# A change to a kernel

A Trainium2 kernel in raw Bass. Each change is traced through the code before it is run; then its result is given, and at the end why.

## The inputs

From the reference program:

~~~python
D_MODEL = 1024
BATCH = 1
SEQ = 2048
DEPTH = 1
D_MIX = D_MODEL
D_CONV = D_MIX // 2
D_REC = D_MIX - D_CONV
CONV_WIDTH = 31
REC_EXPAND = 128
REC_HEADS = D_REC // REC_EXPAND
REC_DK = REC_EXPAND
REC_DV = D_REC // REC_HEADS
CHUNK = 64
D_IN = 2 * D_CONV + 4 * D_REC
IN_SPLITS = (D_CONV, 2 * D_CONV, 2 * D_CONV + D_REC, 2 * D_CONV + 2 * D_REC, 2 * D_CONV + 3 * D_REC)
N_GROUPS = 4
EXPERTS_PER_GROUP = 8
N_EXPERTS = N_GROUPS * EXPERTS_PER_GROUP
TOP_K = 2
D_EXPERT = D_MODEL // 4
EXPERT_BLOCK = 128
EPS = 1e-6
kernel_name = "hybrid_conv_hgrn2_hmoe_adaln"
_drawn_inputs = setup_inputs
def setup_inputs(seed: int = 0) -> dict:
    key = jax.random.key(seed)
    ks = jax.random.split(key, 24)
    nrm = jax.random.normal
    f32 = jnp.float32
    L, D = DEPTH, D_MODEL
    return {
        "x": nrm(ks[0], (BATCH, SEQ, D), f32),
        "c": nrm(ks[1], (BATCH, D), f32),
        "w_ada": nrm(ks[2], (L, D, 6 * D), f32) * (0.5 * D ** -0.5),
        "b_ada": nrm(ks[3], (L, 6 * D), f32) * 0.01,
        "g_pre_mix": 1.0 + 0.01 * nrm(ks[4], (L, D), f32),
        "g_post_mix": 1.0 + 0.01 * nrm(ks[5], (L, D), f32),
        "w_in": nrm(ks[6], (L, D, D_IN), f32) * D ** -0.5,
        "dw_kernel": nrm(ks[7], (L, CONV_WIDTH, D_CONV), f32) * CONV_WIDTH ** -0.5,
        "dw_bias": nrm(ks[8], (L, D_CONV), f32) * 0.01,
        "conv_ln_gain": 1.0 + 0.01 * nrm(ks[9], (L, D_CONV), f32),
        "conv_ln_bias": nrm(ks[10], (L, D_CONV), f32) * 0.01,
        "lb_logits": nrm(ks[11], (L + 1, D_REC), f32) * 0.1,
        "rec_norm_gain": 1.0 + 0.01 * nrm(ks[12], (L, REC_DV), f32),
        "w_out": nrm(ks[13], (L, D_MIX, D), f32) * D_MIX ** -0.5,
        "g_pre_ffn": 1.0 + 0.01 * nrm(ks[14], (L, D), f32),
        "g_post_ffn": 1.0 + 0.01 * nrm(ks[15], (L, D), f32),
        "w_router_group": nrm(ks[16], (L, D, N_GROUPS), f32) * D ** -0.5,
        "b_router_group": nrm(ks[17], (L, N_GROUPS), f32) * 0.01,
        "w_router_expert": nrm(ks[18], (L, D, N_EXPERTS), f32) * D ** -0.5,
        "b_router_expert": nrm(ks[19], (L, N_EXPERTS), f32) * 0.01,
        "w_gate": nrm(ks[20], (L, N_EXPERTS, D, D_EXPERT), f32) * D ** -0.5,
        "w_up": nrm(ks[21], (L, N_EXPERTS, D, D_EXPERT), f32) * D ** -0.5,
        "w_down": nrm(ks[22], (L, N_EXPERTS, D_EXPERT, D), f32) * D_EXPERT ** -0.5,
    }
def setup_inputs(seed=0):
    import zlib
    import numpy as np
    out = dict(_drawn_inputs(seed))
    spreads = {}
    factors = {'g_post_mix': 3.306,
     'dw_bias': 2.996,
     'conv_ln_gain': 3.862,
     'conv_ln_bias': 3.623,
     'lb_logits': 3.434,
     'rec_norm_gain': 3.389,
     'g_post_ffn': 8.0,
     'b_router_expert': 2.958}
    for name, (base, spread) in spreads.items():
        noise = np.random.default_rng([zlib.crc32(name.encode()), seed]).standard_normal(out[name].shape)
        drawn = base * np.exp(spread * noise) if base else spread * noise
        out[name] = __import__('jax').numpy.asarray(drawn.astype(out[name].dtype))
    for name, factor in factors.items():
        out[name] = (out[name] * factor).astype(out[name].dtype)
    return out
~~~

## The kernel

This version passes the check below. Parts that the changes do not touch are left out, as marked.

~~~python
import concourse.bass as bass
from concourse import mybir
from contextlib import ExitStack
F32 = mybir.dt.float32
F32R = mybir.dt.float32r
I32 = mybir.dt.int32
U32 = mybir.dt.uint32
BF16 = mybir.dt.bfloat16
ALU = mybir.AluOpType
ACT = mybir.ActivationFunctionType
AX = mybir.AxisListType
P = 128
D = 1024
KD = D // P
SEQ = 2048
DC = 512
NCH = DC // P
NH = 4
CW = 31
# ... lines 20 to 22 left out
NT = T // P
CH = 64
NTILES = SEQ // P
NG, NEG = 4, 8
NE = NG * NEG
FE = 256
NR = NG + NE
# ... lines 30 to 34 left out
VEC = {}
# ... lines 36 to 39 left out
    VEC[_name] = (_at, _at + _n)
    _at += _n
NVEC = _at
def wait(eng, sem, value):
    if isinstance(value, int) and value <= 0:
        return
    eng.wait_ge(sem, value)
def wait_apart(eng, sem, value, passed):
    eng.wait_ge(sem, value)
    eng.sem_inc(passed, 1)
class Chain:
    def __init__(self, eng, sem, base=0):
        self.eng, self.sem, self.base, self.n = eng, sem, base, 0
    def step(self, ins):
        ins.then_inc(self.sem, 1)
        self.n += 1
    def sync(self):
        wait(self.eng, self.sem, self.base + self.n)
    def link(self, ins):
        self.step(ins)
        self.sync()
def mixer_phase(nc, ap, c):
    with ExitStack() as ctx:
        sb = lambda n, s, d=F32: ctx.enter_context(nc.sbuf_tensor(n, s, d))
        def sem(n):
            c.mixer_sems.append(ctx.enter_context(nc.semaphore(n)))
            return c.mixer_sems[-1]
# ... lines 67 to 76 left out
        xt = win[:, 2].rearrange("p (a n) -> p a n", a=2)
        yt = tiles[:, 1].rearrange("p (a n) -> p a n", a=2)
# ... lines 79 to 87 left out
        yT = sb("yT", [P, 2, KD, P])
# ... lines 89 to 93 left out
        scr = sb("scr", [P, D])
        tmp = sb("tmp", [P, 512])
        decay = sb("decay", [P, NH, T // CH])
        sums = sb("sums", [P, 48])
        early = c.logits[:].rearrange("p t n -> p (t n)")
        cond = c.cols[:, VEC["c"][0]:VEC["c"][1]]
        mod, lbt = early[:, KD:7 * KD], early[:, 7 * KD:7 * KD + 4 * NCH].rearrange("p (a n) -> p a n", a=4)
        bank = [ctx.enter_context(nc.psum_tensor(f"bank{i}", [P, 512], F32)) for i in range(4)]
        pS = ctx.enter_context(nc.psum_tensor("pS", [P, 512], F32))
        pO = ctx.enter_context(nc.psum_tensor("pO", [P, 512], F32))
        bank += [pS, pO]
        pD = ctx.enter_context(nc.psum_tensor("pD", [P, 512], F32))
        pT = ctx.enter_context(nc.psum_tensor("pT", [P, 512], F32))
        vec_in, mask_step, turned, cols_ready, cond_ready = (
            sem(n) for n in ("vec_in", "mask_step", "turned", "cols_ready", "cond_ready"))
        lb_in = sem("lb_in")
        ada_in = [sem(f"ada_in{i}") for i in range(4)] + [sem(f"ada_late_in{i}") for i in range(3)]
# ... lines 111 to 117 stand in the diff
        x_landed = lambda t, i: (x_in[i], 16) if t == 0 else (x_in[i % 2], 16 + 32 * (t - 1) + 16 * (i // 2 + 1))
        win_in = [sem(f"win_in{i}") for i in range(NSLOT)]
# ... lines 120 to 137 left out
        o_squared, o_ms, o_rstd, o_gated = sem("o_squared"), sem("o_ms"), sem("o_rstd"), sem("o_gated")
        oT_psum, yT_rec, yT_conv = sem("oT_psum"), sem("yT_rec"), sem("yT_conv")
# ... lines 140 to 146 stand in the diff
        NPIECE = 12
        GATE, Q, FG, VI, GG = DC, 2 * DC, 3 * DC, 4 * DC, 5 * DC
        PIECES = [((j * P, P), (GATE + j * P, P)) for j in range(NCH)]
# ... lines 150 to 153 left out
        ada_slot = [wo[:, 0:4], wo[:, 4:8]] + [heads_buf[:, 2 * i:2 * i + 2].rearrange("p a (b n) -> p (a b) n", n=D) for i in range(2)]
        ada_slot.append(win[:, 0:2].rearrange("p a (b n) -> p (a b) n", n=D))
# ... lines 156 to 172 stand in the diff
        tile_no = lambda t, w: t * NT - 2 + w
        def present(kind, at, t):
            if kind in TILE_WORK:
                return at[0] >= (2 if t == 0 else 0) and (t < NB or at[0] < 2)
# ... lines 177 to 212 left out
        def _(sp):
            def load_x(t, i):
                wait(sp, proj_ready, t * AU)
# ... lines 216 to 218 left out
            def load_piece(t, j):
                wait(sp, proj_ready, t * AU + 2 * (j - NSLOT) + 2)
                if j == 2:
                    sp.wait_ge(xT_ready, (t + 1) * 2 * NT if t > 0 else 4)
                at = 0
# ... lines 224 to 229 stand in the diff
                for half in range(2):
                    load_ada(sp, 2 * m + half)
# ... lines 232 to 241 left out
            sp.wait_ge(proj_ready, NB * AU)
            load_ada(sp, 10)
# ... lines 244 to 250 stand in the diff
            def load_residual(t, w):
                pool.dma_start(xres[:, w % 2], x_d[tile_no(t, w) * P:tile_no(t, w) * P + P, :]).then_inc(res_in[w % 2], 16)
            def clear_y(g):
                pool.dma_start(ap["y"][g * P:(g + 1) * P, :].rearrange("p (a n) -> p a n", n=64),
                               c.zeros[:].unsqueeze(1).to_broadcast([P, D // 64, 64])).then_inc(y_cleared, 16)
            def store(t, ws):
# ... lines 257 to 264 left out
                for w in ws:
                    g = tile_no(t, w)
                    rows = slice(g * P, (g + 1) * P)
                    pool.wait_ge(x1_ready, g + 1)
                    pool.dma_start(x1_d[rows, :], yt[:, w % 2]).then_inc(x1_stored[w % 2], 16)
                    pool.wait_ge(xn_ready, g + 1)
                    pool.dma_start(xn_d[rows, :], xres[:, w % 2]).then_inc(xn_stored[w % 2], 16)
# ... lines 272 to 275 left out
                    if w + 2 in ws:
                        pool.wait_ge(rT_ready, 2 * g + 2)
# ... lines 278 to 291 stand in the diff
            ch.step(nc.gpsimd.memset(c.causal[0:CH, CH:P], 0.0))
            ch.step(nc.gpsimd.memset(c.restart[:].rearrange("p (n k) -> p n k", k=CH)[:, :, 0:1], 0.0))
            ch.step(nc.gpsimd.memset(c.zeros[:], 0.0))
            ch.step(nc.gpsimd.iota(c.first8[:], [[1, NEG]], base=0, channel_multiplier=0, allow_small_or_imprecise_dtypes=True))
            ch.sync()
            assert ch.n == MASK_STEPS
            pool.dma_start(c.wroute[:, :, 0:NG], ap["w_router_group"][0].rearrange("(k p) n -> p k n", p=P),
                           allow_slow_non_contiguous=True).then_inc(route_in, 16)
            pool.dma_start(c.wroute[:, :, NG:NR],
                           ap["w_router_expert"][0].rearrange("(k p) n -> p k n", p=P)).then_inc(route_in, 16)
# ... lines 302 to 317 stand in the diff
            for s in x1_stored + xn_stored:
                pool.wait_ge(s, NB * 32)
# ... lines 320 to 326 stand in the diff
                    pe.wait_ge(*taken[n])
                taken[n] = reader((kind, i, half), t)
                return bank[n]
            def turn_in(t, i):
                pe.wait_ge(x_normed, t * NT + i + 1)
                for half in range(2):
                    out = take("T", i, half, t - 1)
                    for j in range(4):
# ... lines 335 to 378 stand in the diff
                pe.wait_ge(rest_ready, t * NPIECE + j + 1)
                if n == 0:
                    pe.wait_ge(hT_ready, (t + 1) * NT)
                out = take("A", n, 0, t)
                if j < 8:
                    cols = slice(half * P, (half + 1) * P)
                    for k in range(KD):
                        nc.tensor.matmul(out[:], high[:, k, cols], hT_high[:, k, :], start=(k == 0), stop=False)
                        nc.tensor.matmul(out[:], high[:, k, cols], hT_rest[:, k, :], start=False, stop=False)
                        last = nc.tensor.matmul(out[:], rest[:, k, cols], hT_high[:, k, :], start=False, stop=(k == KD - 1))
# ... lines 389 to 395 left out
                            last = nc.tensor.matmul(to, hT_rest[:, k, tok], high[:, k, :], start=False, stop=(k == KD - 1))
                last.then_inc(proj_ready, 1)
# ... lines 398 to 405 stand in the diff
                if half == 0:
# ... lines 407 to 410 left out
                for k in range(KD):
                    last = nc.tensor.matmul(out[:], yT[:, w % 2, k, :], wo[:, k, half * 512:(half + 1) * 512],
# ... lines 413 to 428 left out
            def mean(t):
                pe.wait_ge(conv_step, (t + 1) * CONV_STEPS)
                wait(pe, masked, t * NT)
# ... lines 432 to 434 left out
            def variance(t):
                wait(pe, o_saved, t * NT)
                for k in range(NCH):
                    pe.wait_ge(squared, t * NCH + k + 1)
                    last = nc.tensor.matmul(pO[:], c.ones[:], sq[:, k, :], start=(k == 0), stop=(k == NCH - 1))
                last.then_inc(var_ready, 1)
            def scores(t, i):
                tok = slice(i * P, (i + 1) * P)
                if i == 0:
                    pe.wait_ge(exp_used, (t + 1) * 3 * NH)
                    pe.wait_ge(centred, (t + 1) * NCH)
                    if t == 0:
                        pe.wait_ge(mod_ready, 1)
                    wait(pe, yT_rec, t * NT)
# ... lines 449 to 458 left out
            def state_sums(t, i):
# ... lines 460 to 464 left out
                for s, out in ((0, pD), (1, pT)):
                    rows = slice(s * CH, (s + 1) * CH)
# ... lines 467 to 470 left out
            def outputs(t, i):
# ... lines 472 to 481 left out
                for s in range(2):
                    at = i * P + s * CH
                    for h in range(NH):
                        last = nc.tensor.matmul(pO[s * CH:(s + 1) * CH, cols_of(h)], qd[:, h, at:at + CH],
                                                c.state[:, s, cols_of(h)], start=False, stop=(s == 1 and h == NH - 1),
                                                skip_group_check=True)
# ... lines 488 to 498 left out
            def gain_rows():
                for r in range(2):
                    pe.wait_ge(diag_ready, r + 1)
                    nc.tensor.matmul(bank[r][:], c.ones[:], diag[r], start=True, stop=True).then_inc(row_done, 1)
                pe.wait_ge(*taken[2])
# ... lines 504 to 510 left out
            def bias_rows():
                pe.wait_ge(*taken[3])
                pe.wait_ge(bias_ready, 1)
                nc.tensor.matmul(bank[3][:, 0:NR], c.ones[0:1, :], c.brow[0:1, :], start=True, stop=True).then_inc(row_done, 1)
# ... lines 515 to 530 left out
            def steps(t):
                for kind, *at in FIRST if t == 0 else TAIL if t == NB else FINAL if t == NB - 1 else MIDDLE:
                    if not present(kind, at, t):
                        continue
                    if kind == "T":
                        turn_in(t + 1, *at)
# ... lines 537 to 557 stand in the diff
                project(t)
                steps(t)
            steps(NB)
        @block.scalar
        def _(act):
            A = nc.scalar.activation
            logs = lambda: act.preload_act_table_set("natural_log_exp_and_others")
            def x_sums(t, i):
                ch = Chain(act, a_norm, t * 2 * NT + 2 * i)
                if i == 0:
                    wait(act, oT_psum, (t - 1) * NT)
                act.wait_ge(*x_landed(t, i))
                ch.link(A(ob[:].rearrange("p a n -> p (a n)"), xt_of(t, i), ACT.Square, accum_out=sums[:, i:i + 1]))
                ch.link(A(sums[:, i:i + 1], sums[:, i:i + 1], ACT.Ln, bias=c.epsc[:], scale=1.0 / D))
                A(sums[:, i:i + 1], sums[:, i:i + 1], ACT.Exp, scale=-0.5).then_inc(x_rstd, 1)
# ... lines 573 to 579 left out
            def high_input(t, i):
# ... lines 581 to 583 left out
                A(hT_high[:, :, tok], hT[:, :, tok], ACT.Copy).then_inc(hT_split, 1)
            def split_piece(t, j):
# ... lines 586 to 593 left out
                else:
                    wait(act, proj_ready, t * AU + 2 * (j - NSLOT) + 2)
                A(win_high[:, j % NSLOT], win[:, j % NSLOT], ACT.Copy).then_inc(high_ready, 1)
            def gates(t):
                for j in range(NCH):
                    act.wait_ge(proj_ready, t * AU + 2 * j + 2)
                    if j == 0:
                        wait(act, ln_normed, t * NCH)
                    A(u[:, j, HALO:], bank[(2 * j + 1) % 4][:], ACT.Sigmoid).then_inc(gate_sig, 1)
                    split_piece(t, j + 2)
                for h in range(NH):
                    n = 8 + 2 * h
                    act.wait_ge(proj_ready, t * AU + n + 1)
                    if h == 0:
                        wait(act, o_ready, t * NT)
                        wait(act, keT_psum, t * NT)
                    A(ke[:, h], bank[n % 4][:], ACT.Sigmoid).then_inc(q_parts, 1)
                    A(qd[:, h], bank[n % 4][:], ACT.Copy).then_inc(q_parts, 1)
                    act.wait_ge(proj_ready, t * AU + n + 2)
                    A(ki[:, h], bank[(n + 1) % 4][:], ACT.Sigmoid).then_inc(q_parts, 1)
                    split_piece(t, NCH + h + 2)
                for h in range(NH):
                    n = t * NH + h
                    act.wait_ge(q_parts, 3 * n + 3)
                    A(ki[:, h], ki[:, h], ACT.Identity, scale=c.oneless[:, h:h + 1], bias=c.lb[:, h:h + 1]).then_inc(forget_ready, 1)
                    act.wait_ge(forget_ready, n + 1)
                    act.wait_ge(q_gated, n + 1)
                    A(ke[:, h], ki[:, h], ACT.Identity, scale=-1.0, bias=c.ones[:, 0:1]).then_inc(ke_ready, 1)
                for j in range(2):
                    for half in range(2):
                        n = 16 + 2 * j + half
                        act.wait_ge(proj_ready, t * AU + n + 1)
# ... lines 626 to 632 stand in the diff
                        n = 20 + 2 * j + half
                        act.wait_ge(proj_ready, t * AU + n + 1)
                        if n == 20:
                            wait(act, o_gated, t * NT)
# ... lines 637 to 648 stand in the diff
            def head_exps(t, h):
                n = t * NH + h
# ... lines 651 to 653 left out
                A(scr[:, 0:T], ki[:, h], ACT.Exp).then_inc(exp_ready, 1)
                A(decay[:, h], ki[:, h, CH - 1::CH], ACT.Exp).then_inc(exp_ready, 1)
                A(scr[:, T:2 * T], ki[:, h], ACT.Exp, scale=-1.0).then_inc(exp_ready, 1)
            def end_exp(t, h):
                act.wait_ge(diff_ready, t * NH + h + 1)
                A(tmp[:], tmp[:], ACT.Exp).then_inc(end_ready, 1)
            def y_sums(t, w):
# ... lines 661 to 666 left out
                wait(act, x1_ready, g - 1)
                wait(act, logit_ready, g - 1)
# ... lines 669 to 675 left out
            def x1_sums(t, w):
# ... lines 677 to 680 left out
                for half in range(2):
                    cols = slice(half * 512, (half + 1) * 512)
                    ch.link(A(xres[:, w % 2, cols], yt[:, w % 2, cols], ACT.Square, accum_out=sums[:, 16 + half:17 + half]))
                ch.link(A(r, sums[:, 16:17], ACT.Identity, bias=sums[:, 17:18]))
                A(r, r, ACT.Ln, bias=c.epsc[:], scale=1.0 / D).then_inc(x1_rstd, 1)
                act.wait_ge(x1_rstd, 2 * g + 1)
                A(r, r, ACT.Exp, scale=-0.5).then_inc(x1_rstd, 1)
            def router_in(t, w):
                g = tile_no(t, w)
                act.wait_ge(x1_stored[w % 2], t * 32 + 16 * (w // 2))
                for half in range(2):
                    act.wait_ge(rT_ready, 2 * g + half + 1)
                    A(yt[:, w % 2, half * 512:(half + 1) * 512], place("r", w, half, t)[:], ACT.Copy).then_inc(rin_ready, 1)
            def squares(t, k):
                act.wait_ge(centred, t * NCH + k + 1)
                A(sq[:, k, :], cv[:, k], ACT.Square).then_inc(squared, 1)
            def variance(t):
                act.wait_ge(var_ready, t + 1)
                A(sq[:, 0, :], pO[:], ACT.Ln, bias=c.epsc[:], scale=1.0 / DC).then_inc(a_ln, 1)
                act.wait_ge(a_ln, 5 * t + 1)
                A(sq[:, 0, :], sq[:, 0, :], ACT.Exp, scale=-0.5).then_inc(ln_rstd, 1)
            def conv_gate(t):
                for k in range(NCH):
                    act.wait_ge(ln_normed, t * NCH + k + 1)
                    A(cv[:, k], cv[:, k], ACT.Silu, scale=col("conv_ln_gain", k), bias=col("conv_ln_bias", k)).then_inc(ln_out, 1)
                logs()
            def save_keys(t, i):
# ... lines 708 to 710 left out
                A(scr[:, (i % 2) * 512:(i % 2 + 1) * 512], pT[:], ACT.Copy).then_inc(keT_ready, 1)
            def square_outputs(t, i):
                act.wait_ge(o_saved, t * NT + i + 1)
                wait(act, o_ms, t * NT + i)
                A(tmp[:], ob[:, i % 2], ACT.Square).then_inc(o_squared, 1)
# ... lines 716 to 721 left out
            def save_turned(t, i):
                act.wait_ge(oT_psum, t * NT + i + 1)
                wait(act, y_ready, 2 * (t * NT + i) - 2)
# ... lines 725 to 742 left out
            FINAL = [("ln", 0), ("ln", 1), ("ln", 2), ("end", 0), ("exps", 0), ("sq", 0), ("sq", 1), ("sq", 2), ("sq", 3),
                     ("exps", 1), ("end", 1), ("ln", 3), ("exps", 2), ("end", 2), ("var",), ("ysum", 0), ("exps", 3),
                     ("end", 3), ("gate",), ("key", 0), ("x1sum", 0), ("ysum", 1), ("key", 1), ("rin", 0), ("osq", 0),
                     ("orstd", 0), ("x1sum", 1), ("key", 2), ("turned", 0), ("rin", 1), ("osq", 1), ("orstd", 1),
                     ("turned", 1), ("ysum", 2), ("x1sum", 2), ("osq", 2), ("key", 3), ("orstd", 2), ("ysum", 3),
                     ("rin", 2), ("x1sum", 3), ("osq", 3), ("orstd", 3), ("rin", 3), ("turned", 2), ("turned", 3)]
            TAIL = [("ysum", 0), ("x1sum", 0), ("ysum", 1), ("rin", 0), ("x1sum", 1), ("rin", 1)]
            def steps(t):
                for kind, *at in FIRST if t == 0 else TAIL if t == NB else FINAL if t == NB - 1 else MIDDLE:
                    if not present(kind, at, t):
                        continue
# ... lines 754 to 772 stand in the diff
                raw_input(0, i)
                high_input(0, i)
# ... lines 775 to 780 left out
        def _(dve):
            V = nc.vector
            def norm_in(t, i):
                dve.wait_ge(x_rstd, t * NT + i + 1)
                V.tensor_scalar(xt_of(t, i), xt_of(t, i), sums[:, i:i + 1], None, ALU.mult).then_inc(x_normed, 1)
            def ada_sums(m, halves=(0, 1)):
                if m in (2, 5):
                    dve.wait_ge(proj_ready, AU if m == 2 else NB * AU)
                for half in halves:
                    p = 2 * m + half
                    dve.wait_ge(*ada_load(p))
                    for k in range(4):
                        w, factor = ada_slot[slot_of(p)][:, k], cond[:, 4 * half + k:4 * half + k + 1]
                        if half == 0 and k == 0:
                            ins = V.tensor_scalar(ada_acc[m], w, factor, None, ALU.mult)
                        else:
                            mod_chain.sync()
                            ins = V.scalar_tensor_tensor(out=ada_acc[m], in0=w, scalar=factor, in1=ada_acc[m],
                                                         op0=ALU.mult, op1=ALU.add)
                        mod_chain.step(ins)
                    mod_chain.sync()
                    dve.sem_inc(ada_summed, 1)
# ... lines 803 to 818 left out
            def conv(t):
                ch = Chain(dve, conv_step, t * CONV_STEPS)
                done = {}
                def gated(j):
                    dve.wait_ge(gate_sig, t * NCH + j + 1)
                    V.tensor_tensor(u[:, j, HALO:], bank[(2 * j) % 4][:], u[:, j, HALO:], ALU.mult).then_inc(u_ready, 1)
                def taps(pair, w0, w1):
                    for w in range(w0, w1):
                        for j in pair:
                            if w == 0:
                                dve.wait_ge(u_ready, t * NCH + j + 1)
                                wait(dve, yT_conv, t * NT)
# ... lines 831 to 833 left out
                            else:
                                dve.wait_ge(conv_step, done[j])
                                ins = V.scalar_tensor_tensor(out=cv[:, j], in0=u[:, j, w:w + T], scalar=tap, in1=cv[:, j],
                                                             op0=ALU.mult, op1=ALU.add)
                            ch.step(ins)
                            done[j] = ch.base + ch.n
                wait(dve, ln_normed, t * NCH)
                for k in range(NCH):
                    src = c.zeros[:, 0:HALO] if t == 0 else halo[:, k]
                    ch.step(V.tensor_copy(u[:, k, 0:HALO], src))
# ... lines 844 to 847 left out
                rest_of_piece(t, 3)
                taps((0, 1), 0, 5)
# ... lines 850 to 857 stand in the diff
                rest_of_piece(t, 5)
                taps((0, 1), 13, 19)
# ... lines 860 to 862 left out
                taps((0, 1), 25, CW)
# ... lines 864 to 892 left out
            def decayed(t, h):
# ... lines 894 to 896 left out
                V.tensor_tensor(qd[:, h], qd[:, h], scr[:, 0:T], ALU.mult).then_inc(exp_used, 1)
                dve.wait_ge(exp_ready, 3 * n + 3)
                dve.wait_ge(diff_ready, n + 1)
                V.tensor_tensor(ki[:, h], ke[:, h], scr[:, T:2 * T], ALU.mult).then_inc(exp_used, 1)
                dve.wait_ge(end_ready, n + 1)
                dve.wait_ge(exp_used, 3 * n + 2)
                V.tensor_tensor(ke[:, h], ke[:, h], tmp[:], ALU.mult).then_inc(exp_used, 1)
            def y_norm(t, w):
                g = tile_no(t, w)
                dve.wait_ge(y_rstd, g + 1)
                wait(dve, x1_stored[w % 2], 16 * (2 * t - 1 + w // 2))
                for half in range(2):
                    cols = slice(half * 512, (half + 1) * 512)
# ... lines 910 to 914 left out
                V.tensor_tensor(yt[:, w % 2], yt[:, w % 2], xres[:, w % 2], ALU.add).then_inc(x1_ready, 1)
            def x1_norm(t, w):
                dve.wait_ge(x1_rstd, 2 * tile_no(t, w) + 2)
                V.tensor_scalar(xres[:, w % 2], yt[:, w % 2], sums[:, 14 + w % 2:15 + w % 2], None, ALU.mult).then_inc(xn_ready, 1)
            def save_logits(t, w):
                g = tile_no(t, w)
                dve.wait_ge(logit_ready, g + 1)
                V.tensor_tensor(c.logits[:, g, :],
                                place("l", w, 0, t)[:, 0:NR], c.brow[:], ALU.add).then_inc(logit_saved, 1)
# ... lines 924 to 1019 left out
            cols = lambda n: c.cols[:, VEC[n][0]:VEC[n][1]]
            m_of = lambda i: mod[:, i * KD:(i + 1) * KD]
            b_ada_of = lambda i: c.cols[:, VEC["b_ada"][0] + i * KD:VEC["b_ada"][0] + (i + 1) * KD]
            def modulation():
                dve.wait_ge(ada_cols_done, 5)
# ... lines 1025 to 1036 left out
            def gains():
# ... lines 1038 to 1041 left out
                V.tensor_tensor(c.brow[0:1, :], c.brow[0:1, :], bank[2][0:1, 0:NR], ALU.add).then_inc(bias_ready, 1)
# ... lines 1043 to 1045 left out
                dve.sem_inc(mod_ready, 1)
            def bias_to_rows():
                dve.wait_ge(row_done, 4)
                mod_chain.link(V.tensor_copy(c.brow[:], bank[3][:, 0:NR]))
                dve.sem_inc(mod_ready, 1)
            def first_groups():
                dve.wait_ge(ln_normed, NB * NCH)
                dve.wait_ge(logit_saved, NTILES - 2)
                choose_group(nc, c, mod_chain.link, EARLY)
            def first_experts():
                choose_expert(nc, c, mod_chain.link, EARLY)
            def last_gain():
                dve.wait_ge(ada_cols_done, MODS)
                mod_chain.link(V.tensor_tensor(c.gcol[:, KD:2 * KD], pS[:, 0:KD], b_ada_of(5), ALU.add))
                mod_chain.link(V.tensor_tensor(c.gcol[:, KD:2 * KD], c.gcol[:, KD:2 * KD], cols("g_post_ffn"), ALU.mult))
            ch = mod_chain = Chain(dve, mod_step)
# ... lines 1062 to 1070 stand in the diff
            ch.link(V.tensor_tensor(lbt[:, 0], l0, l1, ALU.max))
# ... lines 1072 to 1090 stand in the diff
            dve.sem_inc(scale1_ready, 1)
            for i in range(NT):
# ... lines 1093 to 1097 left out
            for t in range(NB):
                conv(t)
                if t == 0:
                    dve.wait_ge(ada_cols_done, 3)
                    mod_chain.link(V.tensor_tensor(m_of(3), pT[:, 3 * KD:4 * KD], b_ada_of(3), ALU.add))
                    dve.sem_inc(mod_ready, 1)
                steps(t)
            steps(NB)
def choose_group(nc, c, link, rows):
    V, n = nc.vector, rows.stop - rows.start
    group, expert = c.logits[:, rows, 0:NG], c.logits[:, rows, NG:NR].rearrange("p t (g e) -> p t g e", g=NG)
    by_group = c.by_group[:, rows]
# ... lines 1110 to 1115 left out
    V, n = nc.vector, rows.stop - rows.start
    link(V.scalar_tensor_tensor(out=c.e8[0][:, rows], in0=c.e8[2][:, rows], scalar=-1e30, in1=c.e8[0][:, rows], op0=ALU.mult, op1=ALU.add))
# ... lines 1118 to 1122 left out
def first_max(nc, c, link, values, best, diff, cand, onehot, rows, n):
    V, tiles = nc.vector, rows.stop - rows.start
    best, index, diff, cand, onehot = best[:, rows], c.t16[1][:, rows], diff[:, rows], cand[:, rows], onehot[:, rows]
    wide = lambda a: a.unsqueeze(2).to_broadcast([P, tiles, n])
    link(V.tensor_reduce(best, values, axis=AX.X, op=ALU.max))
# ... lines 1128 to 1130 left out
    link(V.tensor_reduce(index, cand, axis=AX.X, op=ALU.min))
    link(V.tensor_tensor(onehot, cand, wide(index), ALU.is_equal))
EARLY_ROWS = 8
EARLY, LATE = slice(0, NTILES - 2), slice(NTILES - 2, NTILES)
def routing_stage(nc, ap, c):
    with ExitStack() as ctx:
        sb = lambda n, s, d=F32: ctx.enter_context(nc.sbuf_tensor(n, s, d))
        sem = c.sem
        psum = lambda n: ctx.enter_context(nc.psum_tensor(n, [P, 512], F32))
        NA = 2 * NTILES
        GROUP, NEAR = 8, 20
        lane, blk, turn_of = sb("lane", [P, P], BF16), sb("blk", [P, TAB], BF16), sb("turn_of", [P, NA], BF16)
        here, after, beyond = sb("here", [P, 1]), sb("after", [P, 1]), sb("beyond", [P, 1])
# ... lines 1144 to 1176 left out
    def route_gpsimd(pool):
# ... lines 1178 to 1181 left out
        nc.gpsimd.affine_select(out=behindf[:], in_=behindf[:], compare_op=ALU.is_gt, fill=-1.0,
                                base=0, pattern=[[1, P]], channel_multiplier=-1)
# ... lines 1184 to 1197 left out
        A = nc.scalar.activation
# ... lines 1199 to 1245 left out
        for first, past, tables, rows in ((0, 8, 1, 2), (8, 16, 2, 3), (NEAR, 24, 4, 3), (16, NEAR, 4, 4), (24, NA, 5, 4)):
# ... lines 1247 to 1256 left out
    def route_vector(dve):
        V = nc.vector
# ... lines 1259 to 1317 left out
        L(V.scalar_tensor_tensor(out=spare[:], in0=total[:], scalar=2.0, in1=block_end[:, NE - 1:NE], op0=ALU.mult, op1=ALU.subtract))
# ... lines 1319 to 1325 left out
        V.scalar_tensor_tensor(out=upto[1][:], in0=rank[:], scalar=after[:], in1=counted[:], op0=ALU.is_le, op1=ALU.mult)
        L(V.scalar_tensor_tensor(out=upto[2][:], in0=block_end[:], scalar=here[:], in1=listed[:], op0=ALU.is_le, op1=ALU.mult))
# ... lines 1328 to 1336 left out
        L(V.scalar_tensor_tensor(out=col[:, 2:3], in0=third[:], scalar=float(-NE * WSLOTS), in1=col[:, 2:3], op0=ALU.mult, op1=ALU.add))
        at = 0
# ... lines 1339 to 1352 left out
def load_residual(eng, ap, c, parts):
    for n in parts:
        if 2 * n < EARLY_ROWS:
            rows = c.x1_early[:, 2 * n:2 * n + 2]
        elif n < NTILES // 2 - 1:
            rows = c.x1_all[:, 2 * n - EARLY_ROWS:2 * n - EARLY_ROWS + 2]
        else:
            rows = c.late_rows[:, 0:2 * D].rearrange("p (t n) -> p t n", t=2)
# ... lines 1361 to 1375 left out
    sem = c.sem
# ... lines 1377 to 1394 left out
    py = [psum("py0"), psum("py1")]
# ... lines 1396 to 1559 left out
        A = nc.scalar.activation
# ... lines 1561 to 1628 left out
        V = nc.vector
# ... lines 1630 to 1691 left out
    sem = c.sem
# ... lines 1693 to 1704 left out
        sem(n) for n in ("out_stored", "squared2", "logged", "rstd_ready", "gated", "out_ready"))
# ... lines 1706 to 1727 left out
        A = nc.scalar.activation
# ... lines 1729 to 1777 left out
        V = nc.vector
# ... lines 1779 to 1802 left out
def build(nc, ap, out):
    c = Kept()
    c.mixer_sems = []
    with ExitStack() as ctx:
        sb = lambda n, s, d=F32: ctx.enter_context(nc.sbuf_tensor(n, s, d))
        c.ident, c.ones, c.causal = (sb(n, [P, P]) for n in ("ident", "ones", "causal"))
        c.cols = sb("cols", [P, NVEC])
# ... lines 1810 to 1825 left out
        c.late_rows = sb("late_rows", [P, max(2 * D, NCH * (HALO + T))])
# ... lines 1827 to 1848 left out
        c.sem = lambda n: ctx.enter_context(nc.semaphore(n))
# ... lines 1850 to 1909 left out
~~~

## The check

Each version is built for the chip and then run in the instruction-level simulator with its race detector on. The run must end, and the outputs must be finite and agree with the reference within bounds. A version can fail by a data race, a semaphore race, a deadlock, NaN or inf, wrong values, a read of memory that it has not written, or a refusal by the build. The simulator fills memory that was never written with NaN and refuses most reads of bytes that still belong to an earlier tile. The race detector takes semaphore waits and drains, with what follows from them, as order. Queue order serves between TensorE's matmuls and transposes, except in the row-tile case below; on another engine it does not order a compute instruction's write after an earlier compute instruction's read, whatever the distance. It also counts as data races, when nothing orders them, two engines on one PSUM bank and 32-partition quadrant, reads included; two matmuls from different row tiles of one tiling mode into one bank and quadrant; and two Pool instructions in which different Q7 cores both read or both write the same 16 partitions, the cores being counted from each operand's start partition. A wait on an engine's compute instruction covers its earlier compute instructions. Most reads of SBUF or PSUM bytes last written under another tensor's name are refused, padding included.

## Change 1, to the kernel above

~~~diff
--- before.py
+++ after.py
@@ -111,7 +111,11 @@
         route_in, act_passed = sem("route_in"), sem("act_passed")
         ada_used, ada_summed, ada_cols_done, scale1_ready, mod_ready = (
             sem(n) for n in ("ada_used", "ada_summed", "ada_cols_done", "scale1_ready", "mod_ready"))
-        row_saved = lambda n: (cond_ready, 2 + n)
+        GROUP = P // 4
+        cond_wide = early[:, 8 * NR:8 * NR + KD * GROUP].rearrange("p (k n) -> p k n", k=KD)
+        EARLY_VECS, SPLIT_VEC = ("c", "b_ada", "g_pre_mix"), VEC["g_pre_mix"][1]
+        ROW_ORDER = (0, 1, 2, 3, 6, 7, 8, 9)
+        rows_done = lambda p: (ada_used, 4 * (ROW_ORDER.index(p) + 1))
         mod_step, diag_ready, row_done, bias_ready = (
             sem(n) for n in ("mod_step", "diag_ready", "row_done", "bias_ready"))
         x_in = [sem(f"x_in{i}") for i in range(NT)]
@@ -140,7 +144,8 @@
         a_norm, a_out, a_ln = (sem(n) for n in ("a_norm", "a_out", "a_ln"))
         conv_step, q_gated, ke_ready, y_normed, diff_ready = (
             sem(n) for n in ("conv_step", "q_gated", "ke_ready", "y_normed", "diff_ready"))
-        CONV_STEPS, MASK_STEPS = NCH * CW + 2 * NCH, 11
+        row_saved, col_read, vec_late_in = sem("row_saved"), sem("col_read"), sem("vec_late_in")
+        CONV_STEPS, MASK_STEPS = NCH * CW + 2 * NCH, 12
         block = ctx.enter_context(nc.Block())
         x_d, x1_d, xn_d = ap["x"][0], ap["x1"], ap["xn"]
         w_d = ap["w_in"][0].rearrange("(k p) n -> p k n", p=P)
@@ -156,17 +161,23 @@
         slot_of = lambda p: p if p < 4 else 4 if p >= 10 else p % 2
         ADA_TURN = {6: 1, 7: 1, 8: 2, 9: 2, 4: 3, 5: 3, 10: 1, 11: 2}
         ada_load = lambda p: (ada_in[p], 16) if p < 4 else (ada_in[6 if p >= 10 else 4 + p % 2], 16 * ADA_TURN[p])
-        ada_acc = {m: yT[:, m % 2].rearrange("p k n -> p (k n)") for m in (0, 1, 3)} | {2: yt[:, 0], 5: xt[:, 0]}
+        ada_acc = {m: c.grow for m in (0, 1, 3, 4)} | {2: yt[:, 0], 5: xt[:, 0]}
         diag = [yt[:, 1, 0:512], yt[:, 1, 512:D]]
         def load_ada(eng, p):
             m, half = p // 2, p % 2
             eng.dma_start(ada_slot[slot_of(p)], ap["w_ada"][0, half * 512:(half + 1) * 512, m * D:(m + 1) * D]
                           .rearrange("(k p) n -> p k n", p=P)).then_inc(ada_load(p)[0], 16)
-        def load_vectors(eng):
-            for name in VEC:
+        def load_early_vectors(eng):
+            for name in EARLY_VECS:
                 a, b = VEC[name]
                 eng.dma_start(tmp[a:b, 0:P], ap[name].rearrange("a (k p) -> (a k) p", p=P)).then_inc(vec_in, 16)
-            eng.dma_start(scr[0:CW, 0:DC], ap["dw_kernel"][0]).then_inc(vec_in, 16)
+        def load_late_vectors(eng):
+            for name in VEC:
+                if name not in EARLY_VECS:
+                    a, b = VEC[name]
+                    eng.dma_start(scr[a - SPLIT_VEC:b - SPLIT_VEC, 512:512 + P],
+                                  ap[name].rearrange("a (k p) -> (a k) p", p=P)).then_inc(vec_late_in, 16)
+            eng.dma_start(scr[0:CW, 0:DC], ap["dw_kernel"][0]).then_inc(vec_late_in, 16)
         def win_bytes(t, j):
             per_block = sum(16 * len(PIECES[i]) for i in range(NPIECE) if i % NSLOT == j % NSLOT)
             return t * per_block + sum(16 * len(PIECES[i]) for i in range(j + 1) if i % NSLOT == j % NSLOT)
@@ -224,6 +235,7 @@
                 for a, n in PIECES[j]:
                     sp.dma_start(piece_view(win[:, j % NSLOT])[:, :, at:at + n], w_d[:, :, a:a + n]).then_inc(win_in[j % NSLOT], 16)
                     at += n
+            load_early_vectors(sp)
             for m in range(2):
                 for i in range(2):
                     load_x(0, 2 * m + i)
@@ -244,7 +256,7 @@
             for s in x1_stored:
                 sp.wait_ge(s, 16 * EARLY_ROWS // 2)
             load_residual(sp, ap, c, range(EARLY_ROWS // 2))
-            sp.wait_ge(ada_summed, 8)
+            sp.wait_ge(ada_summed, 3)
             load_ada(sp, 11)
         @block.gpsimd
         def _(pool):
@@ -278,14 +290,15 @@
                         pool.wait_ge(xn_stored[w % 2], t * 32 + 16 * (w // 2))
                         load_residual(t, w + 2)
             ch = Chain(pool, mask_step)
-            ch.step(nc.gpsimd.memset(c.ident[:], 0.0))
+            ch.link(nc.gpsimd.memset(c.ident[:], 0.0))
+            ch.step(nc.gpsimd.affine_select(out=c.ident[:], in_=c.ident[:], compare_op=ALU.not_equal, fill=1.0,
+                                            base=0, pattern=[[-1, P]], channel_multiplier=1))
+            ch.link(nc.gpsimd.memset(cond_wide[:, 0:KD], 0.0))
             ch.step(nc.gpsimd.memset(c.ones[:], 1.0))
             ch.step(nc.gpsimd.memset(c.causal[:], 1.0))
             ch.step(nc.gpsimd.memset(c.restart[:], 1.0))
             ch.step(nc.gpsimd.memset(c.epsc[:], EPS))
             ch.sync()
-            ch.step(nc.gpsimd.affine_select(out=c.ident[:], in_=c.ident[:], compare_op=ALU.not_equal, fill=1.0,
-                                            base=0, pattern=[[-1, P]], channel_multiplier=1))
             ch.step(nc.gpsimd.affine_select(out=c.causal[:], in_=c.causal[:], compare_op=ALU.is_ge, fill=0.0,
                                             base=0, pattern=[[1, P]], channel_multiplier=-1))
             ch.sync()
@@ -302,16 +315,10 @@
             pool.dma_start(c.brow[0:1, 0:NG], ap["b_router_group"]).then_inc(route_in, 16)
             pool.dma_start(c.brow[0:1, NG:NR], ap["b_router_expert"]).then_inc(route_in, 16)
             pool.wait_ge(win_in[1], win_bytes(0, 1))
-            pool.wait_ge(ada_summed, 1)
-            load_ada(pool, 6)
+            for before, p in ((0, 6), (1, 7), (6, 8), (7, 9), (8, 4), (9, 5)):
+                pool.wait_ge(*rows_done(before))
+                load_ada(pool, p)
             pool.wait_ge(ada_summed, 2)
-            load_ada(pool, 7)
-            pool.wait_ge(ada_summed, 5)
-            load_ada(pool, 8)
-            for n, p in enumerate((9, 4, 5)):
-                pool.wait_ge(ada_used, n + 1)
-                load_ada(pool, p)
-            pool.wait_ge(ada_summed, 7)
             pool.dma_start(wo[:], ap["w_out"][0].rearrange("(k p) n -> p k n", p=P)).then_inc(wo_in, 16)
             for t in range(NB + 1):
                 store(t, [w for w in range(NT) if present("y", (w,), t)])
@@ -320,7 +327,7 @@
             pool.wait_ge(y_cleared, (NTILES + 1) * 16)
         @block.tensor
         def _(pe):
-            taken = {4: (cols_ready, 1), 5: (cols_ready, 1)}
+            taken = {4: (cols_ready, 2), 5: (cols_ready, 2)}
             def take(kind, i, half, t):
                 n = bank_of((kind, i, half), t)
                 if n in taken:
@@ -335,44 +342,39 @@
                         k = half * 4 + j
                         last = nc.tensor.transpose(out[:, j * P:(j + 1) * P], xt_of(t, i)[:, k * P:(k + 1) * P], c.ident[:])
                     last.then_inc(xT_ready, 1)
-            def ada_row(outs, p, first, final):
+            def ada_row(outs, p):
+                pe.wait_ge(*ada_load(p))
+                half = p % 2
                 for r in range(2):
                     for k in range(4):
-                        last = nc.tensor.matmul(outs[r][0:1, :], cond[:, 4 * (p % 2) + k:4 * (p % 2) + k + 1],
-                                                ada_slot[slot_of(p)][:, k, r * 512:(r + 1) * 512], start=first and k == 0,
-                                                stop=final and k == 3, skip_group_check=True)
-                last.then_inc(ada_used, 1)
-            def row_to_column(out, j, first):
-                return nc.tensor.matmul(out[:, j:j + 1], c.grow[0:1, j * P:(j + 1) * P], c.ones[0:1, 0:1], start=first, stop=True,
-                                        skip_group_check=True)
-            def late_row():
-                pe.wait_ge(*ada_load(7))
-                ada_row((pS, pO), 7, True, True)
+                        last = nc.tensor.matmul(outs[r][k * GROUP:(k + 1) * GROUP, :], cond_wide[:, 4 * half + k, :],
+                                                ada_slot[slot_of(p)][:, k, r * 512:(r + 1) * 512], start=half == 0,
+                                                stop=half == 1, skip_group_check=True)
+                        if r == 1:
+                            last.then_inc(ada_used, 1)
+            def late_rows():
+                ada_row((pS, pO), 6)
+                ada_row((pS, pO), 7)
             def ada_columns(m):
-                pe.wait_ge(ada_summed, {0: 2, 1: 4, 3: 5, 2: 7, 5: 9}[m])
-                if m == 3:
-                    pe.wait_ge(*row_saved(2))
-                if m == 2:
-                    pe.wait_ge(*row_saved(4))
-                    for j in range(KD):
-                        last = row_to_column(bank[1], j, True)
-                    last.then_inc(ada_cols_done, 1)
+                if m in (2, 5):
+                    pe.wait_ge(ada_summed, {2: 2, 5: 4}[m])
+                else:
+                    pe.wait_ge(row_saved, {0: 2, 1: 4, 3: 6, 4: 8}[m])
                 if m == 5:
                     pe.wait_ge(masked, NB * NT)
-                out = {2: bank[0][:, 0:KD], 5: pS[:, 0:KD]}.get(m, pT[:, m * KD:(m + 1) * KD])
+                out = {4: bank[1][:, 0:KD], 2: bank[0][:, 0:KD], 5: pS[:, 0:KD]}.get(m, pT[:, m * KD:(m + 1) * KD])
                 for j in range(KD):
-                    last = nc.tensor.matmul(out[:, j:j + 1], ada_acc[m][:, j * P:(j + 1) * P],
-                                            c.ones[:, 0:1], start=True, stop=m != 3, skip_group_check=True)
-                    if m == 3:
-                        last = row_to_column(out, j, False)
+                    last = nc.tensor.matmul(out[:, j:j + 1], ada_acc[m][:, j * P:(j + 1) * P], c.ones[:, 0:1],
+                                            start=True, stop=True, skip_group_check=True)
                 last.then_inc(ada_cols_done, 1)
             def ada_half(half):
-                p = 8 + half
                 if half == 0:
                     for n in range(2):
                         pe.wait_ge(*taken[n])
-                pe.wait_ge(*ada_load(p))
-                ada_row(bank[0:2], p, half == 0, half == 1)
+                ada_row(bank[0:2], 8 + half)
+            def middle_columns():
+                ada_columns(4)
+                ada_columns(2)
             def piece_half(t, n):
                 j, half = n // 2, n % 2
                 high, rest = piece_view(win_high[:, j % NSLOT]), piece_view(win_rest[:, j % NSLOT])
@@ -398,8 +400,8 @@
             def project(t):
                 for n in range(2 if t > 0 else 0, AU):
                     piece_half(t, n)
-                    if t == 0 and n == 17:
-                        late_row()
+                    if t == 0 and n == 8:
+                        late_rows()
                     if t == 0 and n == 20:
                         ada_columns(3)
             def y_half(t, w, half):
@@ -537,21 +539,33 @@
                     elif kind == "piece":
                         piece_half(t + 1, *at)
                     elif kind in FIRST_WORK:
-                        {"ada": ada_half, "columns": lambda: ada_columns(2), "rows": gain_rows, "bias": bias_rows}[kind](*at)
+                        {"ada": ada_half, "columns": middle_columns, "rows": gain_rows, "bias": bias_rows}[kind](*at)
                     elif kind in LAST_WORK:
                         ada_columns(5)
                     else:
                         {"y": y_half, "r": router_turn, "l": logits, "mean": mean, "var": variance, "A": scores, "B": state_sums,
                          "O": outputs, "oT": turn_outputs}[kind](t, *at)
+            pe.wait_ge(mask_step, 2)
+            pe.wait_ge(vec_in, 16 * len(EARLY_VECS))
+            nc.tensor.transpose(pS[:, 0:SPLIT_VEC], tmp[0:SPLIT_VEC, 0:P], c.ident[0:SPLIT_VEC, 0:SPLIT_VEC]).then_inc(turned, 1)
+            for i in range(2):
+                turn_in(0, i)
+            pe.wait_ge(cond_ready, 1)
             pe.wait_ge(mask_step, MASK_STEPS)
-            pe.wait_ge(vec_in, 16 * (len(VEC) + 1))
-            nc.tensor.transpose(pS[:, 0:NVEC], tmp[0:NVEC, 0:P], c.ident[0:NVEC, 0:NVEC])
+            ada_row((pD, pT), 0)
+            ada_row((pD, pT), 1)
+            ada_columns(0)
+            pe.wait_ge(vec_late_in, 16 * (len(VEC) - len(EARLY_VECS) + 1))
+            pe.wait_ge(cols_ready, 1)
+            n_late = NVEC - SPLIT_VEC
+            nc.tensor.transpose(pS[:, SPLIT_VEC:NVEC], scr[0:n_late, 512:512 + P], c.ident[0:n_late, 0:n_late])
             for k in range(NCH):
                 last = nc.tensor.transpose(pO[:, k * CW:(k + 1) * CW], scr[0:CW, k * P:(k + 1) * P], c.ident[0:CW, 0:CW])
             last.then_inc(turned, 1)
-            for i in range(3):
-                turn_in(0, i)
-            ada_columns(0)
+            pe.wait_ge(col_read, 1)
+            ada_row((pD, pT), 2)
+            turn_in(0, 2)
+            ada_row((pD, pT), 3)
             ada_columns(1)
             turn_in(0, 3)
             for t in range(NB):
@@ -626,7 +640,7 @@
                         src = bank[n % 4][:].rearrange("p (a b) -> p a b", a=2)
                         A(v[:, 2 * half:2 * half + 2, j * 256:(j + 1) * 256], src, ACT.Copy).then_inc(v_ready, 1)
                         if t == 0 and n == 18:
-                            save_row((pS, pO), 1)
+                            save_row((pS, pO), 7, 2)
                     split_piece(t, 10 + j)
                 for j in range(2):
                     for half in range(2):
@@ -637,12 +651,11 @@
                         src = bank[n % 4][:].rearrange("p (a b) -> p a b", a=2)
                         A(gs[:, 2 * half:2 * half + 2, j * 256:(j + 1) * 256], src, ACT.Silu).then_inc(g_parts, 1)
                 logs()
-            def save_row(rows, uses):
-                act.wait_ge(ada_used, uses)
-                if uses > 1:
-                    act.wait_ge(ada_cols_done, 3)
+            def save_row(rows, p, columns):
+                act.wait_ge(*rows_done(p))
+                wait(act, ada_cols_done, columns)
                 for r in range(2):
-                    A(c.grow[0:1, r * 512:(r + 1) * 512], rows[r][0:1, :], ACT.Copy).then_inc(cond_ready, 1)
+                    A(c.grow[:, r * 512:(r + 1) * 512], rows[r][:], ACT.Copy).then_inc(row_saved, 1)
             def log_forget(t, h):
                 act.wait_ge(ke_ready, t * NH + h + 1)
                 A(ki[:, h], ki[:, h], ACT.Ln).then_inc(logf_ready, 1)
@@ -754,19 +767,25 @@
                     if kind in NEXT_WORK:
                         {"xsum": x_sums, "raw": raw_input, "high": high_input, "split": split_piece}[kind](t + 1, *at)
                     elif kind in FIRST_WORK:
-                        save_row(bank[0:2], 3)
+                        save_row(bank[0:2], 9, 3)
                     else:
                         {"ln": log_forget, "exps": head_exps, "end": end_exp, "sq": squares, "var": variance, "gate": conv_gate,
                          "ysum": y_sums, "x1sum": x1_sums, "rin": router_in, "key": save_keys, "osq": square_outputs,
                          "orstd": outputs_rstd, "turned": save_turned}[kind](t, *at)
-            load_vectors(act)
+            load_late_vectors(act)
+            act.wait_ge(mask_step, MASK_STEPS)
             act.wait_ge(cols_ready, 1)
+            A(cond_wide[:, 0:KD, 0:1], cond.unsqueeze(2), ACT.Silu)
             A(cond, cond, ACT.Silu).then_inc(cond_ready, 1)
             logs()
+            x_sums(0, 0)
+            x_sums(0, 1)
+            save_row((pD, pT), 1, 0)
+            x_sums(0, 2)
+            x_sums(0, 3)
             act.wait_ge(lb_in, 1)
             A(lbt[:, 1:3], lbt[:, 1:3], ACT.Exp).then_inc(cond_ready, 1)
-            for i in range(NT):
-                x_sums(0, i)
+            save_row((pD, pT), 3, 1)
             split_piece(0, 0)
             act.wait_ge(scale1_ready, 1)
             for i in range(NT):
@@ -850,8 +869,6 @@
                 gated(2)
                 taps((0, 1), 5, 7)
                 rest_of_piece(t, 4)
-                if t == 0:
-                    ada_sums(3, (0,))
                 taps((0, 1), 7, 11)
                 gated(3)
                 taps((0, 1), 11, 13)
@@ -1062,9 +1079,18 @@
             ch.step(V.memset(c.state[:], 0.0))
             ch.step(V.memset(c.scoreT[:], 0.0))
             dve.wait_ge(turned, 1)
+            ch.link(V.tensor_copy(c.cols[:, 0:SPLIT_VEC], pS[:, 0:SPLIT_VEC]))
+            dve.sem_inc(cols_ready, 1)
+            norm_in(0, 0)
+            norm_in(0, 1)
+            def save_columns(m):
+                dve.wait_ge(ada_cols_done, m + 1)
+                ch.link(V.tensor_tensor(m_of(m), pT[:, m * KD:(m + 1) * KD], b_ada_of(m), ALU.add))
+            save_columns(0)
+            dve.sem_inc(col_read, 1)
+            dve.wait_ge(turned, 2)
             ch.step(V.tensor_copy(c.taps[:], pO[:, 0:NCH * CW]))
-            ch.step(V.tensor_copy(c.cols[:], pS[:, 0:NVEC]))
-            ch.sync()
+            ch.link(V.tensor_copy(c.cols[:, SPLIT_VEC:NVEC], pS[:, SPLIT_VEC:NVEC]))
             dve.sem_inc(cols_ready, 1)
             lb0 = VEC["lb_logits"][0]
             l0, l1 = c.cols[:, lb0:lb0 + NCH], c.cols[:, lb0 + NCH:lb0 + 2 * NCH]
@@ -1072,19 +1098,14 @@
             ch.step(V.tensor_tensor(lbt[:, 1], l0, lbt[:, 0], ALU.subtract))
             ch.link(V.tensor_tensor(lbt[:, 2], l1, lbt[:, 0], ALU.subtract))
             dve.sem_inc(lb_in, 1)
+            norm_in(0, 2)
+            norm_in(0, 3)
             dve.wait_ge(cond_ready, 2)
             ch.link(V.tensor_tensor(lbt[:, 3], lbt[:, 1], lbt[:, 2], ALU.add))
             ch.link(V.reciprocal(lbt[:, 0], lbt[:, 3]))
             ch.link(V.tensor_tensor(c.lb[:], lbt[:, 1], lbt[:, 0], ALU.mult))
             ch.step(V.tensor_scalar(c.oneless[:], c.lb[:], -1.0, 1.0, ALU.mult, ALU.add))
-            norm_in(0, 0)
-            norm_in(0, 1)
-            ada_sums(0)
-            norm_in(0, 2)
-            norm_in(0, 3)
-            ada_sums(1)
-            dve.wait_ge(ada_cols_done, 2)
-            mod_chain.link(V.tensor_tensor(mod[:, 0:2 * KD], pT[:, 0:2 * KD], c.cols[:, VEC["b_ada"][0]:VEC["b_ada"][0] + 2 * KD], ALU.add))
+            save_columns(1)
             mod_chain.step(V.scalar_tensor_tensor(out=c.scale1[:], in0=m_of(1), scalar=1.0, in1=cols("g_pre_mix"),
                                                   op0=ALU.add, op1=ALU.mult))
             mod_chain.link(V.tensor_copy(c.shift1[:], m_of(0)))
~~~

### Trace

**Step 1. Hunks in diff order.**
- Names: `GROUP` = 32, and `cond_wide` = 8×32 columns of `early` (`c.logits`) from 288. `ROW_ORDER` and `rows_done` go over `ada_used`. `row_saved` was a lambda over `cond_ready` and becomes a semaphore.
- New semaphores `row_saved`, `col_read`, `vec_late_in`; `MASK_STEPS` 11 to 12.
- `ada_acc` for m 0, 1, 3, 4 is `c.grow`. Vector loads split into early (`tmp`, SP) and late (`scr[..., 512:640]`, ACT).
- SP: `load_early_vectors` first; `ada_summed` 8 becomes 3.
- Pool: mask steps reordered, memset of `cond_wide`, a new load loop over p = 6, 7, 8, 9, 4, 5.
- PE: `taken` at `cols_ready` 2, four-group `ada_row`, `ada_columns` reading `c.grow`, `late_rows` at n = 8, new prologue.
- ACT: `save_row` copies 128 partitions. The prologue gains a Silu into `cond_wide` and a reordered `x_sums`/`save_row`.
- DVE: `ada_sums(3, (0,))` removed from `conv`; prologue split around `save_columns` and two `cols_ready` increments.

**Step 2. Does `cond_wide` fit?** `NR` = 36, so 8·36 = 288, and 288 + 256 = 544. The width of `early` is not printed. If `c.logits` holds 16 tiles of 36, it is 576. `mod` and `lbt` take 8 to 72, so nothing overlaps. On that width the range is logits tiles 8 to 15. `save_logits` reaches g = 8 only when t·4 − 2 + w = 8, which is t = 2. The last `cond_wide` reader, row 9, runs in the t = 0 steps. Sizes agree.

**Step 3. Are the mask steps 12?** ident memset 1, ident select 2, `cond_wide` memset 3, ones 4, causal 5, restart 6, epsc 7, causal select 8, causal corner 9, restart 10, zeros 11, first8 12. The assertion holds. PE waits for `mask_step` 2 before its first transpose with `c.ident`. The ident memset is linked before the select, so 2 means the select is done.

**Step 4. The arithmetic of `ada_row`.** Is the matmul legal, and is its sum right? For k = 0..3 the output is `outs[r][32k:32k+32, :]`, with lhsT [128, 32] and rhs [128, 512]. Starts 0, 32, 64, 96 are the four column tiles. The PSUM page of the Trainium skill makes the zero region the bank times the quadrants written, so a `start` in one quadrant leaves the others alone. Half 0 starts and half 1 adds. In each group only row 0 is non-zero, because the other 31 columns of `cond_wide` were set to 0. `save_row` copies all 128 rows, and `ada_columns` sums over partitions against `c.ones[:, 0:1]`. The value is correct.

**Step 5. `ada_used` and `row_saved`.** A row adds 4 (one per k at r = 1). Issue order is 0, 1, 2, 3, then 6, 7 (n = 8), then 8, 9, matching `ROW_ORDER`. `save_row` for p = 1, 3, 7, 9 waits 8, 16, 24, 32. Its two copies each give `row_saved` 2, 4, 6, 8, matching `{0: 2, 1: 4, 3: 6, 4: 8}`. Before overwriting `c.grow`, the waits on `ada_cols_done` are 0, 1, 2, 3, each the count after the previous columns. These agree.

**Step 6. pD, pT, pS in the prologue.** `ada_columns(0)` writes `pT[:, 0:8]` after `row_saved` 2, so ACT has finished reading pT. DVE reads it and raises `col_read`; PE waits for that before `ada_row((pD, pT), 2)`. DVE's read of `pS[:, 0:SPLIT_VEC]` precedes `cols_ready` 1, which PE awaits before transposing into pS again. These close by `pe.wait_ge(col_read, 1)` and `pe.wait_ge(cols_ready, 1)`.

**Step 7. Can the prologue deadlock?** PE needs `x_normed` 2 for the first two turns, and DVE gives it after `cols_ready` 1. ACT issues `x_sums` 0 and 1 before waiting for row 1. PE then does rows 0 and 1. ACT's `lb_in` wait follows `x_sums(0, 3)`; DVE raises it after `turned` 2, which PE reaches before rows 2 and 3. No cycle appears, provided `bank_of` (left out) keeps the first two turns off banks 4 and 5, since those wait for `cols_ready` 2.

**Step 8. Loads.** Slot reuse is p = 6 after row 0, 7 after 1, 8 after 6, 9 after 7, 4 after 8, 5 after 9. Each waits for the completed row. `ada_sums` now serves only m = 2 and 5, giving `ada_summed` 2 and then 3, 4; SP's wait of 3 before p = 11 fits. The removed `ada_sums(3, (0,))` has no waiter left.

**Step 9. The ACT prologue's neighbours.** The new pair is:
`A(cond_wide[:, 0:KD, 0:1], cond.unsqueeze(2), ACT.Silu)`
`A(cond, cond, ACT.Silu).then_inc(cond_ready, 1)`
The first reads `cond`, which is `c.cols` at the `"c"` columns. The second writes those very columns. What orders the write after the earlier read? The first has no `then_inc`, and no `act.wait_ge` stands between the two. `logs()` comes after both. By the check, queue order on ScalarE does not order a write after an earlier read, whatever the distance. The kernel honours that elsewhere: in `decayed`, DVE reads `ke[:, h]`, increments `exp_used`, and performs `dve.wait_ge(exp_used, 3 * n + 2)` before overwriting `ke[:, h]`. No counterpart exists here.

**Step 10. Could another wait cover it?** `act.wait_ge(cols_ready, 1)` and `act.wait_ge(mask_step, MASK_STEPS)` precede both instructions. They order the pair against DVE's copy and Pool's memset, not against each other. The later wait by PE on `cond_ready` 1 covers the first Silu for PE, but comes after the conflicting write. The read and write overlap exactly in 8 columns on 128 partitions, so the pair stays unordered on every schedule.

**Step 11. Weighing.** The layout, counts and PSUM hand-overs hold as far as printed lines show. `VEC` order and `bank_of` are left out and could only add a separate fault. The unordered read and in-place write of `cond` on ScalarE is met early in the mixer prologue and does not depend on timing. The forecast is a data race on the `cond` columns of `c.cols`.

Verdict before the run: it fails with a data race (chance of passing: 6 in 100).

### Result

The version passed the check. It also gave the right result on a Trainium2 chip.

## Why change 1 passed

A near version read memory that it had not written, or went out of bounds:

~~~text
RuntimeError: Attempt to read data for sbuf tensor by_group (id: 19) accessed memory that's potentially conflicting with
  - late_rows (line 1828, 
~~~

From that version to this one:

~~~diff
--- before.py
+++ after.py
@@ -112,7 +112,6 @@
         ada_used, ada_summed, ada_cols_done, scale1_ready, mod_ready = (
             sem(n) for n in ("ada_used", "ada_summed", "ada_cols_done", "scale1_ready", "mod_ready"))
-        row_saved, col_read, vec_late_in = sem("row_saved"), sem("col_read"), sem("vec_late_in")
-        cond_wide = c.by_group
         GROUP = P // 4
+        cond_wide = early[:, 8 * NR:8 * NR + KD * GROUP].rearrange("p (k n) -> p k n", k=KD)
         EARLY_VECS, SPLIT_VEC = ("c", "b_ada", "g_pre_mix"), VEC["g_pre_mix"][1]
         ROW_ORDER = (0, 1, 2, 3, 6, 7, 8, 9)
@@ -146,4 +145,5 @@
         conv_step, q_gated, ke_ready, y_normed, diff_ready = (
             sem(n) for n in ("conv_step", "q_gated", "ke_ready", "y_normed", "diff_ready"))
+        row_saved, col_read, vec_late_in = sem("row_saved"), sem("col_read"), sem("vec_late_in")
         CONV_STEPS, MASK_STEPS = NCH * CW + 2 * NCH, 12
         block = ctx.enter_context(nc.Block())
~~~

The place most easily broken is where `cond_wide` lives. PE reads it from row 0 to row 9, the last inside the steps of t = 0. Here it is `early[:, 8 * NR:8 * NR + KD * GROUP]`: columns 288 to 543 of the logits, clear of `mod` and `lbt` (8 to 71). Those bytes belong to logits tiles 8 to 15. With `tile_no` equal to 4t − 2 + w, tile 8 is first saved at t = 2, behind `dve.wait_ge(logit_ready, g + 1)`, a signal PE gives after row 9.

The near version had `cond_wide = c.by_group`. Its message names a read of `by_group` that conflicts with `late_rows`: the two tensors share bytes, and `late_rows` had been written there. The rule, from the check, is that most reads of bytes last written under another tensor's name are refused. The reader is likely PE's late `ada_row`; the message does not name it.

The ScalarE pair on `cond` was accepted. The second Silu itself reads exactly the bytes the first read. Likely the detector keeps the later read of that engine, which belongs to the writer itself; not run separately. The check's sentence on writes after reads, taken literally, says otherwise. The chip's right result supports this run only.

The trace in hindsight. Step 9 went wrong. It took `A(cond_wide[:, 0:KD, 0:1], cond.unsqueeze(2), ACT.Silu)` followed by the in-place `A(cond, cond, ACT.Silu)` as a certain race, and step 10 called it unordered on every schedule. The check's wording supports that reading, but the pass refutes the certainty. What the trace left unexamined is that the writer reads the same eight columns itself. The `decayed` example has the same shape, since its overwrite of `ke[:, h]` also reads `ke[:, h]`; the wait placed there does not show that the check requires one. That the writer's own read is what decides is likely, not shown.

Step 2 reached the right place and the right tile count, but stopped at t = 2 without quoting `dve.wait_ge(logit_ready, g + 1)`, which orders the overwrite after PE's reads. It also did not ask which name owns the bytes. The counts in steps 3, 5 and 8 recount correctly.

To carry over. When scratch is borrowed from another tensor, find every later writer of those bytes under any name, and the wait that puts it after the last borrowed read. Do not call a same-engine write after read a certain failure when the writer itself reads exactly those bytes.
